# A change to a kernel

A Trainium2 kernel in raw Bass. Each change is traced through the code before it is run; then its result is given, and at the end why.

## The inputs

From the reference program:

~~~python
D_MODEL = 1024
BATCH = 1
SEQ = 512
DEPTH = 1
CHUNK = 64
N_MEM = 256
EPS = 1e-6
ROPE_THETA = 10000.0
NEG = -1e30
A_HEADS = 4
A_DK = 64
A_DV = 2 * A_DK
A_QK_W = A_HEADS * 2 * A_DK
A_WIDTH = A_HEADS * A_DV
Q_BLOCK = 128
B_HEADS = 8
B_DH = 64
B_WIDTH = B_HEADS * B_DH
B_LEFT_CHUNKS = 8
B_MAX_REL = 256
X_HEADS = 4
X_DH = D_MODEL // X_HEADS
D_FF = -(-(8 * D_MODEL) // (3 * 256)) * 256
OFF_QA = 0
OFF_KA = OFF_QA + A_QK_W
OFF_VA = OFF_KA + A_QK_W
OFF_QB = OFF_VA + A_WIDTH
OFF_KB = OFF_QB + B_WIDTH
OFF_VB = OFF_KB + B_WIDTH
OFF_GA = OFF_VB + B_WIDTH
OFF_GB = OFF_GA + D_MODEL
IN_COLS = OFF_GB + D_MODEL
GRID_W = 64
CTX_LEN = 256
D_HYENA = 512
D_GLA = D_MODEL - D_HYENA
GLA_HEADS = 4
GLA_DK = D_GLA // 2
GLA_DV = D_GLA
GLA_HEAD_DK = GLA_DK // GLA_HEADS
GLA_HEAD_DV = GLA_DV // GLA_HEADS
GATE_RANK = 16
GATE_NORMALIZER = 16.0
GLA_CHUNK = 64
SHORT_CONV = 3
FILTER_EMB = 33
FILTER_BANDS = (FILTER_EMB - 1) // 2
FILTER_HIDDEN = 64
FAST_DECAY_PCT = 0.3
def setup_inputs(seed=0):
    out = dict(first_inputs(seed))
    for name, value in second_inputs(seed + 1).items():
        if name != "x":
            out[name + "_2"] = value
    return out
def setup_inputs(seed=0):
    import zlib
    import numpy as np
    out = dict(_drawn_inputs(seed))
    spreads = {}
    factors = {'lam_k1': 3.595,
     'lam_q2': 3.807,
     'rel_bias': 8.0,
     'norm_cross_g': 8.0,
     'norm_mem_g': 6.595,
     'ctx_2': 3.68,
     'c_ctx_2': 4.791,
     'conv_b_2': 3.777,
     'gk_b_fwd_2': 8.0,
     'gk_w_bwd_2': 3.787,
     'gk_b_bwd_2': 8.0,
     'gla_norm_2': 8.0,
     'norm_ffn_g': 5.65,
     'norm_mlp_2': 3.799}
    for name, (base, spread) in spreads.items():
        noise = np.random.default_rng([zlib.crc32(name.encode()), seed]).standard_normal(out[name].shape)
        drawn = base * np.exp(spread * noise) if base else spread * noise
        out[name] = __import__('jax').numpy.asarray(drawn.astype(out[name].dtype))
    for name, factor in factors.items():
        out[name] = (out[name] * factor).astype(out[name].dtype)
    return out
~~~

## The kernel

This version passes the check below. Parts that the changes do not touch are left out, as marked.

~~~python
import collections
from contextlib import ExitStack
import concourse.bass as bass
import numpy as np
from concourse import mybir
ALU = mybir.AluOpType
ACT = mybir.ActivationFunctionType
AX = mybir.AxisListType
F32 = mybir.dt.float32
F32R = mybir.dt.float32r
P = 128
D = 1024
DT = D // P
S = 512
# ... lines 15 to 22 left out
X_HEADS = 4
D_FF = 2816
FT = D_FF // P
# ... lines 26 to 36 left out
EMB, HID = 33, 64
# ... lines 38 to 45 left out
PAIRS = 2
UNFOLD = (("hyp", 6, 0, 2, 8, 0), ("hyp", 10, 1, 3, 2, 1), ("hyp", 7, 6, 4, 3, 4), ("hyp", 11, 7, 5, 6, 5))
# ... lines 48 to 55 stand in the diff
            ("subln_g", 1), ("gla_norm_2", 1), ("hyena_bias_2", 4), ("gk_b_fwd_2", 2),
            ("gk_b_bwd_2", 2), ("c_2", 8), ("c_ctx_2", 8), ("b_ada_2", 48), ("conv_w_2", 36),
# ... lines 58 to 74 left out
class Own:
    def __init__(self, eng, sem):
        self.eng, self.sem, self.n = eng, sem, 0
# ... lines 78 to 80 left out
    def settle(self):
        self.eng.wait_ge(self.sem, self.n)
    def step(self, ins):
        self.mark(ins)
        self.settle()
def build(nc, t, out):
    ctx = ExitStack()
    with ctx:
# ... lines 89 to 96 left out
        def sem(name):
            return ctx.enter_context(nc.semaphore(name))
# ... lines 99 to 108 left out
        acc = place("acc", [P, S])
        tmp = [place(f"tmp{i}", [P, S]) for i in range(4)]
        ident = place("ident", [P, P])
        ones = place("ones", [P, P])
        vec = place("vec", [P, VECS])
        cS = place("cS", [P, DT, 2])
        mod = place("mod", [P, 48, 2])
# ... lines 116 to 122 left out
        ada_part = place("ada_part", [P, S])
        Z = (top[0] + 511) // 512 * 512
        def z(name, kb, shape, dt=F32):
            return place(name, shape, dt, at=Z + int(kb * 1024))
        def hz(name, kb, shape, dt=F32):
            return place(name, shape, dt, at=h_at + int(kb * 1024))
# ... lines 129 to 135 left out
        tok = z("tok", 48, [P, ST, D])
        rope = z("rope", 64, [P, 2, S])
        vecload = z("vecload", 68, [P, 2, P])
        gain_rows = z("gain_rows", 71, [DT, P])
# ... lines 140 to 150 stand in the diff
        attB = [z(f"attB{i}", kb, [P, ST, S]) for i, kb in enumerate((8, 32))]
        pB = [z(f"pB{i}", 96 + 2 * i, [P, S]) for i in range(4)]
# ... lines 153 to 158 left out
        memtok = hz("memtok", 0, [P, 2, D])
        mem_t = [hz(f"mem_t{i}", 8 + i, [P, MEM]) for i in range(2)]
        mem_sq = hz("mem_sq", 10, [P, D])
# ... lines 162 to 173 left out
        ctxtok = z("ctxtok", 88, [P, 2, D])
# ... lines 175 to 231 left out
        yH = hz("yH", 0, [P, DT, S], F32R)
        yL = hz("yL", 16, [P, DT, S], F32R)
        mH = [z(f"mH{i}", 32 * i, [P, DT, S], F32R) for i in range(2)]
        mL = [z(f"mL{i}", 32 * i + 16, [P, DT, S], F32R) for i in range(2)]
        final = z("final", 64, [P, ST, D])
# ... lines 237 to 244 stand in the diff
            v = w.rearrange("(k p) n -> p k n", p=P)[:, k0:k0 + kt, :]
            return lambda i: v[:, :, (i + c0) * P:(i + c0 + 1) * P]
# ... lines 247 to 254 left out
        w_ada = t["w_ada_2"][0].rearrange("(k p) n -> p k n", p=P)
        w_ckv = t["w_ckv"][0]
        gu = t["w_gate_up"][0].rearrange("(k p) n -> p k n", p=P)
# ... lines 258 to 299 left out
        for s_ in stages:
# ... lines 301 to 308 left out
        outs, in_bank, made = 0, {}, collections.Counter()
        parts = [Stage("sa", HT, 2, None), Stage("sb", HT, 2, None, (1, 2, 0))]
        for un in U_:
# ... lines 312 to 325 left out
        def first_u(name):
            return at[name, 0].u
# ... lines 328 to 334 left out
        slab_in = [sem(f"slab_in{i}") for i in range(SLOTS)]
# ... lines 336 to 346 left out
        vec_t, x_t, x_sq, x_c, x_acc, stat_sum, stat_v, stat_r = (
            sem(n) for n in ("vec_t", "x_t", "x_sq", "x_c", "x_acc", "stat_sum",
                             "stat_v", "stat_r"))
        row_kept = sem("row_kept")
        small_ok, rel_moved, r_ok = (sem(n) for n in ("small_ok", "rel_moved", "r_ok"))
        SILU_OK, LAM_EXP = 2, 3
# ... lines 353 to 361 stand in the diff
            ("scored", "maxed", "exped", "normed", "turned", "kept", "pv_done"))
# ... lines 363 to 371 stand in the diff
        mix_high, mem_high, sum_ok, mg_high, o_high, prod_ok, f_high, m_high = (
            sem(n) for n in ("mix_high", "mem_high", "sum_ok", "mg_high", "o_high", "prod_ok", "f_high", "m_high"))
# ... lines 374 to 394 left out
        A_ITEMS, B_ITEMS, C_ITEMS = A_HEADS * ST, B_HEADS * ST, X_HEADS * ST
# ... lines 396 to 398 left out
        def item(g):
            if g < A_ITEMS:
                return "a", g, g // ST, g % ST
            n = g - A_ITEMS
# ... lines 403 to 412 stand in the diff
            k = with_half.index(g)
            return fill_units[k // 2], k % 2
        QUERY_PIECES = (4, 3, 4, 3, 4, 3, 3, 4, 4, 4, 4)
        def cross_some(s_):
            if s_ >= len(QUERY_PIECES):
                return []
            lo = sum(QUERY_PIECES[:s_])
            found = collections.OrderedDict()
            for n in range(lo, lo + QUERY_PIECES[s_]):
# ... lines 422 to 425 left out
        FILL = [(at[name, i], p) for name, i in WEAVE for p in ((0, 1) if name == "hyp" else (None,))]
# ... lines 427 to 429 left out
        PAIR_STEP = [1 + FILL.index((at["uu", HT + k], None)) for k in range(HT)]
        def ended_at(s_):
            un, part = FILL[s_ - 1] if 0 < s_ <= len(FILL) else (None, 0)
            return un if part != 0 else None
        def scaled(n0, k, n):
            return bank((7, 2, 0)[(k - 2) % 3], n) if n0 == 0 and k >= 2 else tmp[k % 3][:, 0:n]
# ... lines 436 to 445 stand in the diff
        @block.sync
# ... lines 447 to 456 stand in the diff
                        sp.wait_ge(low_done, un.u - (SLOTS - 1))
# ... lines 458 to 465 stand in the diff
                if e < SLOTS:
                    load(e, e + 1)
            sp.dma_start(rope[:], t["k_rope"].rearrange("a p s -> p a s")).then_inc(tables_in, 16)
            for k, name in enumerate(("lam_q1", "lam_k1", "lam_q2", "lam_k2")):
                sp.dma_start(lam_parts[:, k, :], t[name][0].partition_broadcast(P)).then_inc(tables_in, 16)
            sp.dma_start(rel_ext[:, 0:REL], t["rel_bias"][0]).then_inc(tables_in, 16)
            load(SLOTS, SLOTS + 2)
            for name, n in VEC_ROWS:
# ... lines 474 to 477 left out
                    src = src.rearrange("a b -> (a b)") if len(src.shape) == 2 else src.rearrange("a b c -> (a b c)")
# ... lines 479 to 488 stand in the diff
                for d, name in enumerate(("gk_w_fwd_2", "gk_w_bwd_2")):
                    at_row = 2 * RANK * f + d * RANK
                    sp.dma_start(gate_raw[at_row:at_row + RANK, d, :], t[name][0]).then_inc(gate_in, 16)
            load(at["ogp", 2].u, first_u("kp"))
            sp.wait_ge(md_ok, 2 * DT)
            sp.dma_start(masks[:], t["k_tri"]).then_inc(gla_in, 16)
            sp.dma_start(reset[:], t["k_reset"]).then_inc(gla_in, 16)
            load(first_u("kp"), len(U_))
            for tt in range(ST):
                if tt % 2:
                    sp.wait_ge(fin_act, tt // 2 + 1)
                else:
                    sp.wait_ge(fin_dve, tt // 2 + 1)
                sp.dma_start(out[0][tt * P:(tt + 1) * P, :], final[:, tt, :]).then_inc(fin_out, 16)
            sp.wait_ge(fin_out, 64)
        @block.gpsimd
        def _(pool):
            pool.memset(ones[:], 1.0).then_inc(const_in, 1)
            for un in U_:
# ... lines 508 to 512 left out
                else:
# ... lines 514 to 519 stand in the diff
                    if un is at[name, i]:
# ... lines 521 to 533 left out
        def _(act):
            own = Own(act, own_a)
            def high(u):
# ... lines 537 to 540 left out
                if u >= SLOTS:
                    act.wait_ge(unit_done, u - SLOTS + 1)
                s_, n = un.stage, width(un.stage)
                if s_.name == "grp":
                    act.activation(quarters(WH[un.slot])[:, :, 0:3, :], three(raw[un.slot]), ACT.Copy).then_inc(high_done, 1)
                    return
                act.activation(WH[un.slot][:, 0:s_.kt, 0:n], raw[un.slot][:, 0:s_.kt, 0:n],
                               ACT.Copy).then_inc(high_done, 1)
# ... lines 549 to 553 left out
            def prep_tile(n0, k, dst):
                act.wait_ge(x_t, n0 + k + 1)
                act.activation(dst, bank(3 + k % 2, MEM), ACT.Copy).then_inc(x_c, 1)
# ... lines 557 to 562 left out
            def side_keep(name, dst):
                act.wait_ge(stat_sum, stat_no[name] + 1)
                act.activation(dst[:], bank(6, MEM), ACT.Copy).then_inc(stat_r, 1)
# ... lines 566 to 602 left out
            act.activation(r[:], bank(7), ACT.Copy).then_inc(r_ok, 1)
# ... lines 604 to 625 left out
            act.activation(cS[:, :, 0], vec[:, VEC_AT["c_2"]:VEC_AT["c_2"] + DT], ACT.Silu).then_inc(small_ok, 1)
            act.activation(cS[:, :, 1], vec[:, VEC_AT["c_ctx_2"]:VEC_AT["c_ctx_2"] + DT], ACT.Silu).then_inc(small_ok, 1)
# ... lines 628 to 631 left out
            def exp_ab(g):
                kind, n, h, qt = item(g)
# ... lines 634 to 646 left out
            def keep_ab(m):
                kind, n, h, qt = item(m)
                act.wait_ge(turned["ab"], m + 1)
                if kind == "a" and h >= 2:
                    act.wait_ge(pv_done["ab"], h - 1)
                if kind == "b" and n >= 1:
                    act.wait_ge(pv_done["ab"], A_HEADS + n // 8)
                dst = (attA if kind == "a" else attB)[h % 2]
                act.activation(dst[:, 0:qt + 1, qt * P:(qt + 1) * P],
                               bank(7, (qt + 1) * P).rearrange("p (t c) -> p t c", c=P),
                               ACT.Copy).then_inc(kept["ab"], 1)
            for g in range(STEPS):
                if g < AB:
                    exp_ab(g)
                un, part = half_at(g)
# ... lines 662 to 669 left out
                if g == AB + 1:
                    act.wait_ge(maxed["ab"], AB)
                    for k in range(4):
                        act.wait_ge(head_n, k + 1)
                        act.activation(yaH[:, k, :], qA[:, k, :], ACT.Copy).then_inc(y_high, 1)
                if g == AB + 2:
                    for k in range(3):
                        act.wait_ge(out_b, k + 1)
                        act.activation(ybH[:, k, :], qB[:, k, :], ACT.Copy).then_inc(y_high, 1)
            act.wait_ge(out_b, 4)
            act.activation(ybH[:, 3, :], qB[:, 3, :], ACT.Copy).then_inc(y_high, 1)
# ... lines 681 to 686 left out
            for i in range(2 * DT):
                j = i // 2 + i % 2 * DT
                act.wait_ge(bank_free, at["gate", j].out + 1)
# ... lines 690 to 696 stand in the diff
                    if k:
                        memory_high(k - 1)
                    act.wait_ge(sum_ok, k + 1)
                    act.activation(mgH[:, k, :], tmp[1 + 2 * (k % 2)][:], ACT.Copy).then_inc(mg_high, 1)
            memory_high(DT - 1)
            root_table()
            side_root("mem", 8)
            def crossed(un):
                if un.i == 0:
                    side_keep("mem", rm)
# ... lines 707 to 720 left out
            def keep_c(m):
                h, qt = m // ST, m % ST
                act.wait_ge(turned["c"], m + 1)
                if h >= 2:
                    act.wait_ge(pv_done["c"], h - 1)
                act.activation(pcT[h % 2][:, :, qt * P:(qt + 1) * P],
                               bank(7, MEM).rearrange("p (t c) -> p t c", c=P), ACT.Copy).then_inc(kept["c"], 1)
            def high_c(h):
                act.wait_ge(pv_done["c"], h + 1)
# ... lines 730 to 732 left out
            for i in range(3):
                high(at["cq", i].u + SLOTS)
            for s_ in range(C_ITEMS + 2):
                if s_ < C_ITEMS:
                    exp_c(s_)
                for un in cross_ended(s_):
                    high(un.u + SLOTS)
# ... lines 740 to 743 left out
            high_c(X_HEADS - 1)
# ... lines 745 to 771 stand in the diff
                if i % 2 == 0:
                    act.wait_ge(bank_free, un.out + 1)
                    act.activation(tmp[i // 2 % 3][:], tmp[i // 2 % 3][:], ACT.Silu).then_inc(silu_done, 1)
# ... lines 775 to 790 stand in the diff
                    act.dma_start(fw[:, 2, :], t["filt_w3_2"][0]).then_inc(filt_in, 16)
                    for k, name in enumerate(("filt_b1_2", "filt_b2_2", "filt_b3_2", "filt_freq_2")):
                        for e in range(2):
                            act.dma_start(fvec[HID * e:HID * e + HID, k:k + 1], t[name].rearrange("a p -> p a")).then_inc(filt_in, 16)
            for i in range(8):
                high(at["dn0", i].u + SLOTS)
                if i == 3:
                    act.dma_start(decay[:], t["k_decay"].rearrange("(t p) c -> p t c", p=P)).then_inc(filt_in, 16)
# ... lines 799 to 801 left out
                if i == 2:
# ... lines 803 to 815 stand in the diff
                    act.wait_ge(ab_done, tt + 1)
                    for j in range(2):
                        ins = act.activation(abH[:, j, tt, :], ab[j][:], ACT.Copy)
# ... lines 819 to 824 left out
            def modulate(n0, shift, dh, tiles=range(DT)):
                for k in tiles:
                    act.wait_ge(md_t, DT + n0 // 2 + k + 1)
                    act.activation(dh[:, k, :], scaled(n0, k, S), ACT.Identity, bias=shift(k)).then_inc(md_h, 1)
            def context_high(tiles):
                for k in tiles:
                    act.activation(cH[:, k, :], ctxT[:, k, :], ACT.Identity, bias=mod[:, k, 1:2]).then_inc(md_h, 1)
            def keep_spec(un, dst):
                if un.i < HT - 1:
                    act.wait_ge(spec_done, (HT - 1) * "ab".index(un.stage.name[1]) + un.i + 1)
                else:
                    high(un.u + SLOTS)
                act.activation(dst, bank(un.bank), ACT.Copy).then_inc(bank_free, 1)
# ... lines 838 to 852 left out
            def soft(g):
# ... lines 854 to 857 left out
                act.activation(a[:], a[:], ACT.Ln, bias=ones[:, 0:1]).then_inc(g_ln, 1)
# ... lines 859 to 874 left out
            def keep_kend(g):
                act.wait_ge(kend_mm, g + 1)
                act.activation(kendT[g][:], bank(7).rearrange("p (t c) -> p t c", c=P), ACT.Copy)
                act.activation(kendcT[g][:], bank(2, MEM).rearrange("p (t c) -> p t c", c=P), ACT.Copy).then_inc(kend_kept, 1)
# ... lines 879 to 894 left out
            def high_Y(k):
                for c, (banks, places) in enumerate(zip(folded(k), ((k, 4 + k), (2 + k, 6 + k)))):
                    act.wait_ge(y_t, PAIRS * k + c + 1)
                    for b, q in zip(banks, places):
                        act.activation(YH[:, q, :], bank(b), ACT.Copy).then_inc(y_h, 1)
            for name, i in (("ogp", 0), ("ogp", 1), ("grp", 0), ("ogp", 2), ("ogp", 3)):
                high(at[name, i].u + SLOTS)
                if (name, i) == ("ogp", 1):
                    act.wait_ge(gate_in, 128)
                    act.activation(gate_w[:], gate_raw[:], ACT.Copy).then_inc(gate_h, 1)
# ... lines 905 to 919 left out
            for s_ in range(len(FILL) + 1):
# ... lines 921 to 929 left out
                if s_ == 8:
                    act.wait_ge(bank_free, at["ogp", 3].out + 1)
                    for k in range(HT):
                        act.activation(og[:, k, :], og[:, k, :], ACT.Silu).then_inc(own_a, 1)
# ... lines 934 to 936 left out
                for tt in range(HT):
                    if TURN_STEP[tt] == s_:
                        act.wait_ge(wt_mm, tt + 1)
                        act.activation(wtH[:, tt, :], bank(5 + tt % 2), ACT.Copy).then_inc(wt_h, 1)
                if un is at["hyp", 3]:
                    high_Y(0)
                if un is at["uu", 1]:
                    act.wait_ge(gh_y, G_HEADS)
                    for k in range(HT):
                        act.activation(yH[:, HT + k, :], og[:, k, :], ACT.Copy).then_inc(og_h, 1)
# ... lines 947 to 950 left out
            for c in range(HT):
                act.wait_ge(yc_ok, c + 1)
                act.activation(yH[:, c, :], tmp[2 + c % 2][:], ACT.Copy).then_inc(yc_h, 1)
# ... lines 954 to 989 left out
        def _(pe):
# ... lines 991 to 1045 left out
            def opening(name, rh, rl, order, ready, group, high_first=None):
                first = [at[name, j] for j in range(group)]
# ... lines 1048 to 1066 left out
            def tiles(n0=0, n=DT):
# ... lines 1068 to 1139 left out
            pe.transpose(ps[:, 4, P:P + n], vecload[0:n, 1, :], ident[0:n, 0:n]).then_inc(vec_t, 1)
# ... lines 1141 to 1179 left out
            def score_ab(g):
                kind, n, h, qt = item(g)
                nk = (qt + 1) * P
                if kind == "a":
                    for i in range(2):
# ... lines 1185 to 1189 left out
                        for o in range(2):
                            half_q = slice(at_q + 64 * o, at_q + 64 * o + 64)
                            for c in range(2):
                                rows = slice(64 * c, 64 * c + 64)
# ... lines 1194 to 1197 left out
                else:
# ... lines 1199 to 1202 left out
                    for o in range(2):
                        half_q = slice(qt * P + 64 * o, qt * P + 64 * o + 64)
                        for e in range(2):
                            rows = slice(64 * e, 64 * e + 64)
# ... lines 1207 to 1211 left out
            def turn_ab(m):
                kind, n, h, qt = item(m)
# ... lines 1214 to 1220 left out
            def weigh_a(h):
# ... lines 1222 to 1227 left out
                ins.then_inc(pv_done["ab"], 1)
            def weigh_b(p):
# ... lines 1230 to 1239 left out
                ins.then_inc(pv_done["ab"], 1)
# ... lines 1241 to 1243 left out
            for g in range(STEPS):
# ... lines 1245 to 1248 left out
                if g in HEAD_STEPS:
# ... lines 1250 to 1253 left out
                    pe.matmul(bank(6), ones[:], tmp[h][:], start=True, stop=True).then_inc(head_mm, 1)
                un, part = half_at(g)
# ... lines 1256 to 1264 left out
            for i in range(2 * DT):
                yh, yl = (ybH, ybL) if i % 2 else (yaH, yaL)
                if i == 0:
                    opening("up", yh, yl, tiles(0, 4), y_ok, 1)
                    continue
                if i == 1:
# ... lines 1271 to 1277 stand in the diff
            pe.wait_ge(tok_rr, 1)
            spread(6, 8, 2).then_inc(stat_sum, 1)
# ... lines 1280 to 1283 left out
            for lo in (0, 4):
                values("mv", tokens("mv", (memH, memL), 2, lo), lo)
# ... lines 1286 to 1302 left out
            def weigh_c(h):
# ... lines 1304 to 1310 left out
                ins.then_inc(pv_done["c"], 1)
# ... lines 1312 to 1343 left out
                    weigh_c(m // ST - 1)
            for un in (co0, co1, co2):
# ... lines 1346 to 1352 stand in the diff
                    piece(un, oH, oL, (6, 7), 6, DT)
                else:
# ... lines 1355 to 1377 stand in the diff
                    pe.wait_ge(filt_in, 16 * 12)
                else:
                    pe.wait_ge(f_sin, i)
                for e in range(2):
                    w, src = (fw[:, i, :], fh[(i - 1) % 2][0:HID, :]) if i else (fw[0:EMB, 0, :], zT[:])
                    ins = pe.matmul(ps[HID * e:HID * e + HID, 6, :], w, src, start=True, stop=True, skip_group_check=True)
                ins.then_inc(f_mm, 1)
            def filter_out(tt):
                if tt == 0:
                    pe.wait_ge(filt_in, 16 * 15)
# ... lines 1388 to 1390 left out
                for o in range(2):
                    for j in range(2):
                        rows = slice(HID * j, HID * j + HID)
                        ins = pe.matmul(ps[64 * o:64 * o + 64, (3, 6)[tt % 2] + j, :],
                                        fh[0][rows, tt * P + 64 * o:tt * P + 64 * o + 64], fout[rows, :],
                                        start=True, stop=True, skip_group_check=True)
                ins.then_inc(f_out, 1)
            pe.wait_ge(small_ok, SILU_OK)
            for i in range(2 * FT):
                if i == 0:
                    opening("gu", hH, hL, tiles(), res["co"], 1)
                    stat("co")
                else:
                    unit(at["gu", i], hH, hL)
# ... lines 1405 to 1413 stand in the diff
                if i in (1, 3, 5):
                    filter_mm(i // 2)
            filter_out(0)
            for i in range(8):
# ... lines 1418 to 1430 stand in the diff
                if i == 1:
                    pe.wait_ge(mod_ok, 1)
                    pe.wait_ge(nsum_ok, HT)
                    for c in range(HT):
                        ins = pe.matmul(ps[:, 5, c:c + 1], nsum[:, c * P:(c + 1) * P], ones[:, 0:1], start=True,
                                        stop=True, skip_group_check=True)
# ... lines 1437 to 1439 left out
            token_sums(acc, 0)
# ... lines 1441 to 1544 left out
            def scores_gla(j):
# ... lines 1546 to 1549 left out
                for d in range(2):
                    g = 2 * d + j
                    for b in range(ST):
                        for n in range(2):
                            c = slice(b * P + n * CHUNK, b * P + (n + 1) * CHUNK)
                            at_c = d * 256 + b * CHUNK
                            for e in range(2):
                                rows = slice(64 * e, 64 * e + 64)
# ... lines 1558 to 1562 left out
            def weigh_gla(j):
# ... lines 1564 to 1572 left out
                for b in range(ST):
                    c = slice(b * P, (b + 1) * P)
                    for d in range(2):
                        g = 2 * d + j
                        for n in (2 * b, 2 * b + 1):
                            tok_rows = slice(64 * (n % 2), 64 * (n % 2) + 64)
                            for e in range(2):
                                rows = slice(64 * e, 64 * e + 64)
# ... lines 1581 to 1719 left out
        def _(dve):
# ... lines 1721 to 1804 left out
            def evict_ab(g):
                un, part = half_at(g)
# ... lines 1807 to 1815 left out
            def max_ab(g):
                kind, n, h, qt = item(g)
# ... lines 1818 to 1832 left out
            def norm_ab(g):
                kind, n, h, qt = item(g)
# ... lines 1835 to 1845 left out
            def keep_out(head):
# ... lines 1847 to 1851 left out
                elif head % 2:
                    dve.wait_ge(pv_done["ab"], A_HEADS + (head - A_HEADS) // 2 + 1)
                    dve.tensor_copy(qB[:, (head - A_HEADS) // 2, :], bank(2)).then_inc(out_b, 1)
            def y_low(k):
                src, yh, yl = (qA, yaH, yaL) if k < 4 else (qB, ybH, ybL)
                dve.wait_ge(y_high, k + 1)
                dve.tensor_tensor(yl[:, k % 4, :], src[:, k % 4, :], yh[:, k % 4, :].bitcast(F32),
                                  ALU.subtract).then_inc(y_ok, 1)
# ... lines 1860 to 1893 left out
            dve.wait_ge(y_ok, DT)
# ... lines 1895 to 1920 left out
            def residual(name, scale=None, g=None, squares=True, done=None, second=None, after=None, ahead=None, hi=None):
                if squares:
                    own.step(dve.memset(acc[:], 0.0))
                def one(un):
# ... lines 1925 to 1952 left out
                    dve.tensor_tensor(acc[:], acc[:], tmp[un.i % 2][:], ALU.add).then_inc(res[done], 1)
# ... lines 1954 to 1958 left out
            dve.wait_ge(stat_r, stat_no["mem"] + 1)
# ... lines 1960 to 1977 left out
            def out_c(h):
                dve.wait_ge(pv_done["c"], h + 1)
# ... lines 1980 to 1994 left out
            out_c(X_HEADS - 1)
            residual("co", g="norm_ffn_g", done="co")
# ... lines 1997 to 2036 stand in the diff
                i = un_i // 2
# ... lines 2038 to 2046 left out
            def filter_rows(un_i):
                tt = un_i // 2
                if un_i % 2 == 0:
                    dve.wait_ge(filt_in, 16 * 15)
# ... lines 2051 to 2069 left out
            residual("dn0", squares=False, after=filter_layer)
            own.step(dve.memset(nsum[:], 0.0))
# ... lines 2072 to 2082 stand in the diff
                                                  vec[:, VEC_AT[name]:VEC_AT[name] + DT], ALU.add, ALU.mult))
            own.settle()
# ... lines 2085 to 2156 left out
            dve.wait_ge(gla_in, 32)
# ... lines 2158 to 2164 left out
            def sums(g):
# ... lines 2166 to 2218 left out
            def conv(un):
# ... lines 2220 to 2223 left out
                dve.wait_ge(conv_t, 1 + (HYP_FIRST + HYP_LAST).index(tile))
# ... lines 2225 to 2242 left out
            def masked(j):
# ... lines 2244 to 2251 left out
                for h in range(2):
                    for e in range(2):
                        rows = slice(64 * e, 64 * e + 64)
# ... lines 2255 to 2475 left out
def kernel(**inputs):
# ... lines 2477 to 2489 left out
    for i, (shape, dtype) in enumerate(_OUTS):
        dt = _mybir.dt.from_np(_np.dtype(dtype))
        outs.append(nc.dram_tensor(f"out_{i}_dram", shape, dt, kind="ExternalOutput").ap())
# ... lines 2493 to 2496 left out
~~~

## The check

Each version is built for the chip and then run in the instruction-level simulator with its race detector on. The run must end, and the outputs must be finite and agree with the reference within bounds. A version can fail by a data race, a semaphore race, a deadlock, NaN or inf, wrong values, a read of memory that it has not written, or a refusal by the build. The simulator fills memory that was never written with NaN and refuses most reads of bytes that still belong to an earlier tile.

## Change 1, to the kernel above

~~~diff
--- before.py
+++ after.py
@@ -48,8 +48,11 @@
 COS_AT, SIN_AT = (0, 1, 8, 2), (4, 5, 3, 6)
 STATE_ORDER = (0, 2, 1, 3)
 SLOTS = 3
-ADA = (("v", 4), ("v", 5), ("p", 0), ("v", 6), ("v", 7), ("p", 1), ("v", 8), ("v", 9), ("p", 2), ("v", 10), ("v", 11), ("p", 3))
-ADA_USES = (("p", 2, 8), ("p", 5, 14), ("s", 0, 17), ("p", 8, 20), ("p", 11, 26), ("s", 1, 29))
+ADA_SETS = 4
+ADA_OPS, ADA_HALVES = 32 * ADA_SETS, 6 * ADA_SETS
+ADA_LAST = (3, 7, 11, 15, 23, 31)
+ADA_TAKEN = (1, 2, 3, 4, 6, 8)
+ADA_SUMS_AT = (10, 17, 24, 32)
 SLAB_KT = 8
 VEC_ROWS = [("norm_mix_g", 8), ("norm_cross_g", 8), ("norm_mem_g", 8), ("norm_ffn_g", 8),
             ("norm_final_g", 8), ("norm_mix_2", 8), ("norm_mlp_2", 8), ("norm_final_2", 8),
@@ -140,11 +143,9 @@
         lam_parts = z("lam_parts", 70, [P, 4, A_DK])
         bias_t = z("bias_t", 80, [P, B_HEADS, S])
         rows = z("rows", 89, [P, S])
-        mod_rows = hz("mod_rows", 0, [8, 8, P])
-        mod_rows2 = hz("mod_rows2", 4, [32, P])
-        ada_sum = ([z(f"ada_sum{i}", 66 + 2 * i, [P, S]) for i in range(3)] + [ada_part]
-                   + [z("ada_sum4", 91, [P, S]), z("ada_sum5", 93, [P, S]), acc, ada_part])
-        ada_w = [z(f"ada_w{i}", kb, [P, DT, S]) for i, kb in enumerate((28, 72))]
+        mod_rows = hz("mod_rows", 0, [16 * ADA_SETS, P])
+        ada_sum = [z(f"ada_sum{i}", kb, [P, S]) for i, kb in enumerate((91, 93, 104))] + [acc, ada_part, tmp[3]]
+        ada_w = [z(f"ada_w{i}", kb, [P, DT // 2, S]) for i, kb in enumerate((72, 80, 28, 36))]
         rel_ext = z("rel_ext", 16, [B_HEADS, 768])
         attA = [z(f"attA{i}", 48 + 8 * i, [P, ST, S]) for i in range(2)]
         pA = [z(f"pA{i}", 64 + 4 * i, [P, 2, S]) for i in range(4)]
@@ -237,8 +238,7 @@
         ps = ctx.enter_context(nc.psum_tensor("ps", [P, 8, S], F32))
         def bank(i, n=S, m=P):
             return ps[0:m, i, 0:n]
-        mod_dram = nc.dram_tensor("mod_rows_dram", (P, D), F32, kind="Internal")
-        mod2_dram = nc.dram_tensor("mod_sums_dram", (8, S), F32, kind="Internal")
+        mod_dram = nc.dram_tensor("mod_sums_dram", (4 * ADA_SETS, S), F32, kind="Internal")
         x_dram = nc.dram_tensor("x_kept_dram", (P, DT, S), F32, kind="Internal")
         bias_dram = nc.dram_tensor("bias_ext", (B_HEADS, 768), F32, kind="Internal")
         def columns(w, k0=0, kt=DT, c0=0):
@@ -353,9 +353,8 @@
         spec_done = sem("spec_done")
         rot_done, rope_r, v_done, sig_done = (
             sem(n) for n in ("rot_done", "rope_r", "v_done", "sig_done"))
-        ada_done, mod_in, mod_mm = (
-            sem(n) for n in ("ada_done", "mod_in", "mod_mm"))
-        ada_in = [sem(f"ada_in{i}") for i in range(2)]
+        ada_done, mod_mm = sem("ada_done"), sem("mod_mm")
+        ada_in = [sem(f"ada_in{i}") for i in range(4)]
         row_out, ada_v = sem("row_out"), sem("ada_v")
         scored, maxed, exped, normed, turned, kept, pv_done = (
             {k: sem(f"{n}_{k}") for k in ("ab", "c")} for n in
@@ -363,9 +362,10 @@
         pv_out = sem("pv_out")
         out_a, out_b = sem("out_a"), sem("out_b")
         head_sq, head_mm, head_v, head_r = (sem(n) for n in ("head_sq", "head_mm", "head_v", "head_r"))
-        y_ok, silu_done, mem_in, own_v, own_a, mod_ok = (
-            sem(n) for n in ("y_ok", "silu_done", "mem_in", "own_v", "own_a", "mod_ok"))
-        ctx_in, gla_in, filt_in = (sem(n) for n in ("ctx_in", "gla_in", "filt_in"))
+        y_ok, silu_done, side_in, own_v, own_a, mod_ok = (
+            sem(n) for n in ("y_ok", "silu_done", "side_in", "own_v", "own_a", "mod_ok"))
+        gla_in, filt_in = sem("gla_in"), sem("filt_in")
+        MEM_IN, CTX_IN = 16, 32
         gate_in, gate_h, gate_ok = (sem("gate_" + n) for n in ("in", "high", "ok"))
         og_h, yc_ok, yc_h = (sem(n) for n in ("og_h", "yc_ok", "yc_h"))
         h_ok, y_high, head_n = sem("h_ok"), sem("y_high"), sem("head_n")
@@ -403,10 +403,13 @@
             return "b", n, n // 8 * 2 + n % 2, n % 8 // 2
         fill_units = [at["qkb", i] for i in range(8)] + [at["gate", i] for i in range(16)]
         with_half = [g for g in range(STEPS) if g not in HEAD_STEPS]
-        def ada_taken(n):
-            if ADA[n][0] == "v":
-                return ada_v, sum(kind == "v" for kind, _ in ADA[:n + 1])
-            return ada_done, [use[:2] for use in ADA_USES].index(("p", n)) + 1
+        def ada_block(h):
+            return (4 + 2 * (h // 6), 5 + 2 * (h // 6), h // 6)[h % 6 // 2]
+        def ada_taken(h):
+            return 8 * (h // 6) + ADA_TAKEN[h % 6]
+        def ada_fetches(i):
+            before, now = (min(ADA_OPS, 9 * (j // 2) - (1 if j % 2 else 6)) for j in (i - 1, i))
+            return [h for h in range(4, ADA_HALVES) if before <= 32 * ((h - 4) // 6) + ADA_LAST[(h - 4) % 6] < now]
         def half_at(g):
             if g not in with_half:
                 return None, 0
@@ -436,10 +439,10 @@
         def folded(k):
             return ((at["uu", HT + k].bank, at["uu", HT + k + 2].bank), (at["uu", k].bank, at["uu", k + 2].bank))
         block = ctx.enter_context(nc.Block())
-        def fetch_ada(eng, n, tiles):
-            at_col = ADA[n][1] * S
-            for k in tiles:
-                eng.dma_start(ada_w[n % 2][:, k:k + 2, :], w_ada[:, k:k + 2, at_col:at_col + S]).then_inc(ada_in[n % 2], 16)
+        def fetch_ada(eng, h):
+            at_col, k0 = ada_block(h) * S, h % 2 * (DT // 2)
+            for k in (0, 2):
+                eng.dma_start(ada_w[h % 4][:, k:k + 2, :], w_ada[:, k0 + k:k0 + k + 2, at_col:at_col + S]).then_inc(ada_in[h % 4], 16)
         CONSTS_IN = 2
         last_un, LAST_BANK = at["m2_3", DT - 1], (at["m2_3", DT - 1].bank, 6)
         token_half = (slice(0, MEM), slice(MEM, S))
@@ -447,10 +450,12 @@
         def _(sp):
             sp.dma_start(ident[:], t["k_square"][0]).then_inc(tok_in, 16)
             sp.dma_start(gain_rows[:], t["norm_mix_g"].rearrange("a (n p) -> (a n) p", p=P)).then_inc(tok_in, 16)
-            def load_ada(n, part):
-                if (n, part) == (0, 0):
+            def load_ada(h):
+                if h == 0:
+                    sp.wait_ge(pv_done["c"], X_HEADS)
+                if h == 2:
                     sp.wait_ge(unit_done, first_u("gu"))
-                fetch_ada(sp, n, (4 * part, 4 * part + 2))
+                fetch_ada(sp, h)
             def load(lo, hi):
                 for un in U_[lo:hi]:
                     if un.u >= SLOTS:
@@ -458,8 +463,8 @@
                     s_ = un.stage
                     dst = wide(raw[un.slot]) if s_.wide else raw[un.slot][:, 0:s_.kt, 0:width(s_)]
                     sp.dma_start(dst, s_.source(un.i)).then_inc(slab_in[un.slot], 16)
-                    if s_.name == "gu" and 0 <= un.i - SLOTS < 4:
-                        load_ada((un.i - SLOTS) // 2, (un.i - SLOTS) % 2)
+                    if s_.name == "gu" and un.i in (0, 1, 3, 4):
+                        load_ada((0, 1, 3, 4).index(un.i))
             for e in range(DT // 2):
                 some = slice(2 * e * P, (2 * e + 2) * P)
                 sp.dma_start(tok[:, :, some], t["x"][0].rearrange("(t p) d -> p t d", p=P)[:, :, some]).then_inc(tok_q[e], 16)
@@ -479,10 +484,10 @@
                 sp.dma_start(vecload[c:c + n, side, :], src.rearrange("(n p) -> n p", p=P)).then_inc(vec_in, 16)
             load(SLOTS + 2, at["up", 3].u)
             sp.wait_ge(unit_done, first_u("up"))
-            sp.dma_start(memtok[:], t["mem"][0].rearrange("(t p) d -> p t d", p=P)).then_inc(mem_in, 16)
+            sp.dma_start(memtok[:], t["mem"][0].rearrange("(t p) d -> p t d", p=P)).then_inc(side_in, 16)
             load(at["up", 3].u, at["cq", 3].u)
             sp.wait_ge(bank_free, first_out("cq"))
-            sp.dma_start(ctxtok[:], t["ctx_2"][0].rearrange("(t p) d -> p t d", p=P)).then_inc(ctx_in, 16)
+            sp.dma_start(ctxtok[:], t["ctx_2"][0].rearrange("(t p) d -> p t d", p=P)).then_inc(side_in, 16)
             load(at["cq", 3].u, at["ogp", 2].u)
             sp.wait_ge(const_in, CONSTS_IN)
             for f in range(4):
@@ -514,6 +519,10 @@
                     pool.tensor_tensor(WL[un.slot][:, 0:s_.kt, 0:n], raw[un.slot][:, 0:s_.kt, 0:n],
                                        WH[un.slot][:, 0:s_.kt, 0:n].bitcast(F32),
                                        ALU.subtract).then_inc(low_done, 1)
+                if s_.name in ("gu", "dn0") and 3 <= un.u - first_u("gu") <= 2 * FT + 1 and (un.u - first_u("gu")) % 2:
+                    p = (un.u - first_u("gu") - 3) // 2
+                    pool.wait_ge(silu_done, 2 * p + 1)
+                    pool.tensor_tensor(tmp[p % 3][:], tmp[p % 3][:], r[:], ALU.mult).then_inc(silu_done, 1)
                 if un is at["qp", 0]:
                     pool.memset(gate_raw[:], 0.0).then_inc(const_in, 1)
                 for n, (name, i, one, two, less, both) in enumerate(UNFOLD):
@@ -690,7 +699,7 @@
                 act.activation(gates[:, j, :], gates[:, j, :], ACT.Sigmoid).then_inc(sig_done, 1)
                 high(at["up", i].u + SLOTS)
                 if i in (4, 6):
-                    act.wait_ge(mem_in, 16)
+                    act.wait_ge(side_in, MEM_IN)
                     side_square(memtok[:, i // 2 - 2, :], mem_sq, 6 + i // 2, 7 + i // 2)
                 if i % 2:
                     k = i // 2
@@ -745,27 +754,19 @@
             def context(un):
                 squared(un, g="norm_ffn_g")
                 if un.i in (3, 5):
-                    act.wait_ge(ctx_in, 16)
+                    act.wait_ge(side_in, CTX_IN)
                     side_square(ctxtok[:, un.i // 2 - 1, :], ctx_sq, 9 + un.i // 2, 10 + un.i // 2)
                 prep_tile(16, un.i, ctxT[:, un.i, :])
             follow("co", context)
             stat("ffn", r)
             side_root("ctx", 10)
             def keep_rows(m):
-                kind, n, _ = ADA_USES[m]
                 if m:
                     act.wait_ge(row_out, 16 * m)
                 act.wait_ge(ada_done, m + 1)
-                if kind == "p":
-                    block = ADA[n][1]
-                    act.activation(rows[:, 0:256], bank(5, 256), ACT.Copy).then_inc(row_kept, 1)
-                    act.wait_ge(row_kept, m + 1)
-                    act.dma_start(mod_dram[:, block * 256:(block + 1) * 256], rows[:, 0:256]).then_inc(row_out, 16)
-                else:
-                    act.activation(rows[:], bank(5), ACT.Copy).then_inc(row_kept, 1)
-                    act.wait_ge(row_kept, m + 1)
-                    act.dma_start(mod2_dram[4 * n:4 * n + 4, :],
-                                  rows[0:97:32, :]).then_inc(row_out, 16)
+                act.activation(rows[:], bank(5), ACT.Copy).then_inc(row_kept, 1)
+                act.wait_ge(row_kept, m + 1)
+                act.dma_start(mod_dram[4 * m:4 * m + 4, :], rows[0:97:32, :]).then_inc(row_out, 16)
             for i in range(2 * FT):
                 un = at["gu", i]
                 high(un.u + SLOTS)
@@ -775,16 +776,14 @@
                 else:
                     act.wait_ge(prod_ok, i // 2 + 1)
                     act.activation(fH[:, i // 2, :], bank(un.bank), ACT.Copy).then_inc(f_high, 1)
-                    n = i // 2
-                    if 2 <= n < len(ADA):
-                        act.wait_ge(*ada_taken(n - 2))
-                        fetch_ada(act, n, range(0, DT, 2))
+                for h in ada_fetches(i):
+                    act.wait_ge(ada_v, ada_taken(h - 4))
+                    fetch_ada(act, h)
                 if i == 3:
                     side_keep("ctx", rc)
-                for m, use in enumerate(ADA_USES):
-                    if use[2] == i - 1:
-                        keep_rows(m)
-                if i == 30:
+                if i - 1 in ADA_SUMS_AT:
+                    keep_rows(ADA_SUMS_AT.index(i - 1))
+                if i == 34:
                     act.dma_start(zT[:], t["k_z"]).then_inc(filt_in, 16)
                     act.dma_start(fw[0:EMB, 0, :], t["filt_w1_2"][0]).then_inc(filt_in, 16)
                     act.dma_start(fw[:, 1, :], t["filt_w2_2"][0]).then_inc(filt_in, 16)
@@ -803,13 +802,8 @@
                     for e in range(2):
                         act.dma_start(fout[HID * e:HID * e + HID, :], t["filt_wout_2"][0][:, e * D_HY:(e + 1) * D_HY]).then_inc(filt_in, 16)
                 if i == 4:
-                    act.wait_ge(row_out, 16 * len(ADA_USES))
-                    act.dma_start(mod_rows2[:], mod2_dram[:, :].rearrange("b (m p) -> (b m) p", p=P)).then_inc(mod_in, 16)
-                    for q in range(2):
-                        for e in range(2):
-                            first = 32 * (2 * q + e)
-                            act.dma_start(mod_rows[:, 4 * e + 2 * q:4 * e + 2 * q + 2, :],
-                                          mod_dram[first:first + 2, :].rearrange("c (m p) -> m c p", p=P)).then_inc(mod_in, 16)
+                    act.wait_ge(row_out, 16 * ADA_SETS)
+                    act.dma_start(mod_rows[:], mod_dram[:, :].rearrange("b (m p) -> (b m) p", p=P)).then_inc(row_out, 16)
             def high_ab(un):
                 if un.i % 2:
                     tt = un.i // 2
@@ -1271,7 +1265,7 @@
                     pe.wait_ge(y_ok, DT)
                 unit(at["up", i], yh, yl)
                 if i == 1:
-                    pe.wait_ge(mem_in, 16)
+                    pe.wait_ge(side_in, MEM_IN)
                 if i % 2:
                     prep_tile(memtok, 2, 8, i // 2)
             opening("out", mgH, mgL, tiles(), res["up"], 1)
@@ -1346,7 +1340,7 @@
                 pe.wait_ge(pv_out, 6)
                 piece(un, oH, oL, (4, 5), 4, DT)
             pe.wait_ge(pv_out, 2 * X_HEADS)
-            pe.wait_ge(ctx_in, 16)
+            pe.wait_ge(side_in, CTX_IN)
             for i in range(DT):
                 un = at["co", i]
                 if i < 3:
@@ -1355,23 +1349,12 @@
                     unit(un, oH, oL)
                 prep_tile(ctxtok, 2, 16, i)
             def ada(m):
-                kind, b, _ = ADA_USES[m]
                 if m:
                     pe.wait_ge(row_kept, m)
-                if kind == "s":
-                    pe.wait_ge(ada_v, 4 * (b + 1))
-                    for j in range(4):
-                        ins = pe.matmul(ps[32 * j:32 * j + 1, 5, :], ones[:, 0:1], ada_sum[4 * b + j][:],
-                                        start=True, stop=True, skip_group_check=True)
-                    ins.then_inc(ada_done, 1)
-                    return
-                pe.wait_ge(ada_in[b % 2], 64 * (b // 2 + 1))
-                for k in range(0, DT, 2):
-                    for q in range(2):
-                        for e in range(2):
-                            j = 32 * (2 * q + e)
-                            ins = pe.matmul(ps[j:j + 2, 5, 0:256], cS[:, k + q, :], ada_w[b % 2][:, k + q, e * 256:(e + 1) * 256],
-                                            start=(k == 0), stop=(k == DT - 2), skip_group_check=True)
+                pe.wait_ge(ada_v, 8 * (m + 1))
+                for j in range(4):
+                    ins = pe.matmul(ps[32 * j:32 * j + 1, 5, :], ones[:, 0:1], ada_sum[(4 * m + j) % 6][:],
+                                    start=True, stop=True, skip_group_check=True)
                 ins.then_inc(ada_done, 1)
             def filter_mm(i):
                 if i == 0:
@@ -1405,9 +1388,8 @@
                 if i == 2:
                     pe.wait_ge(tok_rr, 2)
                     spread(6, 10, 2).then_inc(stat_sum, 1)
-                for m, use in enumerate(ADA_USES):
-                    if use[2] == i:
-                        ada(m)
+                if i in ADA_SUMS_AT:
+                    ada(ADA_SUMS_AT.index(i))
             pe.wait_ge(bank_free, at["gu", 29].out + 1)
             for i in range(8):
                 unit(at["dn0", i], fH[:, 0:8], fL[:, 0:8])
@@ -1418,13 +1400,8 @@
                 unit(at["dn1", i], fH[:, 8:15], fL[:, 8:15])
                 if i in (1, 3, 5):
                     filter_out(i // 2 + 1)
-            pe.wait_ge(mod_in, 80)
-            for c in range(2):
-                for e in range(2):
-                    for q in range(2):
-                        pe.matmul(ps[:, 5, c * 16 + e * 8:c * 16 + e * 8 + 8], mod_rows[:, 4 * e + 2 * q + c, :], ident[0:8, 0:8],
-                                  start=(q == 0), stop=(q == 1), skip_group_check=True)
-            pe.transpose(ps[:, 5, 32:64], mod_rows2[:], ident[0:32, 0:32]).then_inc(mod_mm, 1)
+            pe.wait_ge(row_out, 16 * (ADA_SETS + 1))
+            pe.transpose(ps[:, 5, 0:64], mod_rows[:], ident[0:64, 0:64]).then_inc(mod_mm, 1)
             pe.wait_ge(bank_free, at["gu", 43].out + 1)
             for i in range(8):
                 unit(at["dn2", i], fH[:, 15:22], fL[:, 15:22])
@@ -1997,40 +1974,44 @@
             stat("ffn")
             side_stat(10, 12)
             dve.wait_ge(stat_r, stat_no["ffn"] + 1)
-            def ada_steps(n, lo, hi):
-                if not 0 <= n < len(ADA) or ADA[n][0] != "v":
-                    return
-                if lo == 0:
-                    dve.wait_ge(ada_in[n % 2], 64 * (n // 2 + 1))
-                made = ada_taken(n)[1]
-                if made == 8 and hi == DT:
-                    dve.wait_ge(ada_done, 3)
-                for k in range(lo, hi):
-                    w, c = ada_w[n % 2][:, k, :], cS[:, k, 0:1]
-                    if k == 0:
-                        own.step(dve.tensor_scalar(bank(6), w, c, None, ALU.mult))
-                    elif k < DT - 1:
-                        own.step(dve.scalar_tensor_tensor(bank(6), w, c, bank(6), ALU.mult, ALU.add))
-                    else:
-                        dve.scalar_tensor_tensor(ada_sum[made - 1][:], w, c, bank(6), ALU.mult, ALU.add).then_inc(ada_v, 1)
+            def ada_op(o):
+                s_, j = divmod(o, 32)
+                n, k, c = (j // 8, j % 8, 0) if j < 16 else (2, (j - 16) // 2, j % 2)
+                h, m = 6 * s_ + 2 * n + k // 4, 4 * s_ + n + c
+                if k % 4 == 0 and c == 0:
+                    dve.wait_ge(ada_in[h % 4], 32 * (h // 4 + 1))
+                w, by, sums = ada_w[h % 4][:, k % 4, :], cS[:, k, c:c + 1], bank(6 if c else 4)
+                if k == 0:
+                    own.step(dve.tensor_scalar(sums, w, by, None, ALU.mult))
+                elif k == 3:
+                    dve.scalar_tensor_tensor(sums, w, by, sums, ALU.mult, ALU.add).then_inc(ada_v, 1)
+                    dve.wait_ge(ada_v, 8 * s_ + 2 * n + c + 1)
+                elif k < DT - 1:
+                    own.step(dve.scalar_tensor_tensor(sums, w, by, sums, ALU.mult, ALU.add))
+                else:
+                    if m >= 6:
+                        dve.wait_ge(ada_done, (m - 6) // 4 + 1)
+                    dve.scalar_tensor_tensor(ada_sum[m % 6][:], w, by, sums, ALU.mult, ALU.add).then_inc(ada_v, 1)
+                    dve.wait_ge(ada_v, 8 * s_ + (2 * n + 2 if n < 2 else 7 + c))
+            def ada_ops(lo, hi):
+                for o in range(max(lo, 0), min(hi, ADA_OPS)):
+                    ada_op(o)
             dve.wait_ge(small_ok, SILU_OK)
             for p in range(FT):
                 gate_un, up_un = at["gu", 2 * p], at["gu", 2 * p + 1]
                 dve.wait_ge(unit_done, gate_un.u + 1)
                 dve.tensor_tensor(tmp[p % 3][:], bank(gate_un.bank), r[:], ALU.mult).then_inc(bank_free, 1)
-                ada_steps(p - 2, 3, DT)
+                ada_ops(9 * p - 6, 9 * p - 1)
                 dve.wait_ge(unit_done, up_un.u + 1)
-                own.step(dve.tensor_tensor(bank(up_un.bank), bank(up_un.bank), r[:], ALU.mult))
-                dve.wait_ge(silu_done, p + 1)
+                dve.wait_ge(silu_done, 2 * p + 2)
                 dve.tensor_tensor(bank(up_un.bank), bank(up_un.bank), tmp[p % 3][:], ALU.mult).then_inc(prod_ok, 1)
-                if p == 11:
-                    dve.wait_ge(ada_done, 3)
+                ada_ops(9 * p - 1, 9 * p)
                 dve.wait_ge(f_high, p + 1)
                 rest(bank(up_un.bank), fH[:, p, :], fL[:, p, :]).then_inc(bank_free, 1)
                 taken(up_un)
                 if p == 1:
                     dve.wait_ge(stat_r, stat_no["ctx"] + 1)
-                ada_steps(p - 1, 0, 3)
+                ada_ops(9 * p, 9 * p + 3)
             def filter_layer(un_i):
                 if un_i not in (1, 3, 5):
                     return
@@ -2072,11 +2053,12 @@
             residual("dn1", squares=False, after=filter_rows)
             dve.wait_ge(mod_mm, 1)
             b_ada = vec[:, VEC_AT["b_ada_2"]:VEC_AT["b_ada_2"] + 48]
+            made = ps[:, 5, 0:16 * ADA_SETS].rearrange("p (s j) -> p s j", j=16)
             for c in range(2):
-                dve.tensor_tensor(mod[:, 0:16, c].rearrange("p (b e m) -> p e b m", e=2, m=2),
-                                  ps[:, 5, c * 16:(c + 1) * 16].rearrange("p (e b m) -> p e b m", e=2, m=2),
-                                  b_ada[:, 0:16].rearrange("p (b e m) -> p e b m", e=2, m=2), ALU.add)
-            dve.tensor_tensor(mod[:, 16:48, 0], ps[:, 5, 32:64], b_ada[:, 16:48], ALU.add).then_inc(mod_ok, 1)
+                dve.tensor_tensor(mod[:, 0:16, c].rearrange("p (s j) -> p s j", j=4), made[:, :, 8 + 4 * c:12 + 4 * c],
+                                  b_ada[:, 0:16].rearrange("p (s j) -> p s j", j=4), ALU.add)
+            dve.tensor_tensor(mod[:, 16:48, 0].rearrange("p (s j) -> p s j", j=8), made[:, :, 0:8],
+                              b_ada[:, 16:48].rearrange("p (s j) -> p s j", j=8), ALU.add).then_inc(mod_ok, 1)
             dve.wait_ge(mod_ok, 1)
             for c, (name, m, col) in enumerate((("norm_mix_2", 8, 0), ("norm_mix_2", 8, 1), ("norm_mlp_2", 32, 0))):
                 own.mark(dve.scalar_tensor_tensor(gain[:, c, :], mod[:, m:m + DT, col], 1.0,
~~~

### Trace

1. Hunks, in order.
 - Constants: `ADA` becomes four sets, each of 32 DVE ops and 6 half-block fetches.
 - SBUF: `ada_sum` has six places (91, 93, 104 KB, `acc`, `ada_part`, `tmp[3]`). `ada_w` is four 8 KB buffers at 72, 80, 28, 36. `mod_rows` is [64, P].
 - DRAM: one `mod_dram` of (16, 512).
 - Semaphores: four `ada_in`; `side_in` merges mem and ctx; `mod_in` goes and `row_out` serves it.
 - SP: `load_ada` runs at gu 0, 1, 3, 4, with new waits.
 - Pool: multiplies `tmp[p % 3]` by `r` and increments `silu_done`.
 - ACT: fetches follow `ada_fetches`; rows are kept at i = 11, 18, 25, 33; the filter loads move to 34; one DMA fills `mod_rows`.
 - PE: only ones-matmuls into bank 5, then one 64-row transpose.
 - DVE: `ada_op` in banks 4 and 6; `up*r` is dropped; the `p == 11` wait is dropped; the `mod` assembly is new.

2. Op mapping. For j<16, n = j//8 and k = j%8. Otherwise n=2, k = (j-16)//2, c = j%2. `ada_v` increments in set 0 fall at o = 3, 7, 11, 15, 22, 23, 30, 31, giving 1 to 8. The waits after k=3 are 1, 3, 5, 6, and after k=7 they are 2, 4, 7, 8. These match. `ADA_TAKEN` (1,2,3,4,6,8) is the count at each half's last reader, and `ADA_LAST` (3,7,11,15,23,31) the matching op.

3. Can a fetch overwrite a half still being read? Half h goes to `ada_w[h % 4]`, after `ada_v` reaches `ada_taken(h - 4)`. For h=4 that is 1, the last op on h=0. For h=8 it is `ada_taken(4)` = 6, after both c ops at k=3. Each fetch adds 32 and DVE waits `32 * (h // 4 + 1)`; the previous 32 was waited on before `ada_v` rose. No mixed increments.

4. Can ACT and DVE wait on each other? At ACT i=2p, DVE has issued ops below 9(p-1)+3 = 9p-6 before the gate's `bank_free`. At i=2p+1, ops below 9p-1 precede `prod_ok`. These are exactly the bounds in `ada_fetches`. h=4 is fetched at i=3 (3 < 8) and needed at o=16, in p=2. h=9 (start 44, predecessor's last op 31) has 13 ops of slack, and checkpoints are at most 5 ops apart. Last fetch: h=23 follows op 103 and is used from o=120. No cycle.

5. PE sums. `ada(0)` after unit 10 needs `ada_v` 8; o=31 falls in p=4's first chunk (30..34), needing only unit 8. `ada(1)` after 17: o=63 is in p=7's third chunk, needing unit 15 and `f_high` 8, which ACT gives at i=15. `ada(2)` after 24: o=95 is in p=11's first chunk, unit 22. `ada(3)` after 32: o=127 is in p=14's third chunk, unit 29. `row_kept` m comes at ACT i=11, 18, 25, earlier than each use.

6. Is a sum overwritten while PE still reads it? m=6 takes slot 0 and waits `ada_done` 1; m=8, 9 also wait 1, replacing m=2, 3. m=10 waits 2, m=12 waits 2 (replaces 6), m=14 waits 3 (replaces 8). All match. m=14 is o=126 in p=14, while PE has given the third sum after unit 24. No deadlock.

7. Banks. Does bank 6 collide with the ctx statistics, spread by PE after gu 2 and read by ACT at i=3? Its first ada use is o=17 at p=2, and DVE waits `stat_no["ctx"] + 1` at p=1. Bank 4 is first written at p=0's third chunk. The printed earlier user is `prep_tile(16, 7)`, copied by ACT before its first Silu, which DVE has awaited. The gu bank list is left out, so nothing printed shows a clash there. `filter_out(0)` on banks 3, 4 comes after the gu loop and the filter chain.

8. `silu_done` now has two incrementers. Could ACT's Silu p+1 stand in for Pool's increment p? That Silu waits for gate p+1's `bank_free`, which DVE issues after `wait_ge(silu_done, 2 * p + 2)`. So counts alternate ACT, Pool. Pool multiplies at offsets 3 to 45, p=0 to 21, and 45 is dn0 unit 1. Its `high` is issued by ACT at i=42 before Silu 21, so Pool proceeds. All operands are SBUF, legal for Pool. silu·r·up equals silu·(up·r). `r` was awaited by DVE before p=0.

9. The removed `p == 11` wait protected `ada_sum` at 66..72, evidently from fH or fL column 11 (a range starting at 44). No sum lives there now. By that inference column 14 starts at 72, where `ada_w[0]` lies; its last half h=20 ends at o=107, p=12. `ada_w[1]` at 80 (column 18) ends with h=21 at o=111. Both are consumed in time. The exact fH and fL places are left out.

10. `ada_sum[0]`, `[1]` and `rows` lie in `ctxtok` (88..96). The first sum write is o=7 at p=1, after PE passed co's transposes and ACT its squares, joined through `unit_done` and `silu_done`. `ada_w[0]` is fetched after `pv_done["c"]` 4 rather than after all of co; not every user of 72..88 is printed. h=2, 3 wait `unit_done` of all co. SP reaches the gu 0 load after co's low parts up to co 5, so its new wait is already reachable. The occupant of 104..106 is not printed; pB ends at 104.

11. `side_in`: ctx is issued after `bank_free` reaches `first_out("cq")`, past PE's wait at up 1 and ACT's at up 4 and 6, so value 16 came from mem alone. `row_out`: each store is awaited, then 64, then the load makes 80. The Trainium skill's DMA page asks that a dependent DMA wait on the first one's completion semaphore, and the wait on 64 does so.

12. Layout. DRAM row 4s+j splits into four 128-runs, so PSUM column is 16s+4j+m. Columns 0..7 are blocks 4+2s and 5+2s, mod 16+8s..; columns 8..11 and 12..15 are block s for c = 0, 1, mod 4s... The assembly slices agree, and in=[64,128] with `ident[0:64, 0:64]` gives [128,64]. Each DVE op has at most one PSUM tensor input, within the PSUM page's rule.

13. Every printed count closes. The riskiest new access is the early fetch into 72..88, held by `sp.wait_ge(pv_done["c"], X_HEADS)`; beside it stands bank 4, held by the `silu_done` wait. The remaining doubt is hidden placement, so the forecast is a pass.

Verdict before the run: it passes the check (chance of passing: 77 in 100).

### Result

The version passed the check. It also gave the right result on a Trainium2 chip.

## Why change 1 passed

A near version failed with a data race:

~~~text
PsumBankConflict: PSUM bank conflict (core 0): DVE WRITE(ps) and the earlier PE WRITE(ps) both use PSUM bank 6, partitions 0-31, and nothing orders them: the earlier instruction is PE instruction #2547 and engine DVE is only synchronized with PE instructions through #2521.
Prior Instruction I-6596 :  PE Matmult out=[dt.float32@ps_set+3200:[[4096, 128], [1, 128]]] in=[dt.float32@ident_67_set:[[128, 128], [1, 128]], dt.float32@tok_r_76_set+11:[[12, 128], [0, 128]]] start_tensor_calc=True stop_tensor_calc=True is_transpose=True tile_size=(128, 128) tile_position=(0, 0)  update:S[stat_sum]++1
[cut]
~~~

From that version to this one:

~~~diff
--- before.py
+++ after.py
@@ -1981,10 +1981,10 @@
                 if k % 4 == 0 and c == 0:
                     dve.wait_ge(ada_in[h % 4], 32 * (h // 4 + 1))
-                w, by, sums = ada_w[h % 4][:, k % 4, :], cS[:, k, c:c + 1], bank(4 if c else 6)
+                w, by, sums = ada_w[h % 4][:, k % 4, :], cS[:, k, c:c + 1], bank(6 if c else 4)
                 if k == 0:
                     own.step(dve.tensor_scalar(sums, w, by, None, ALU.mult))
                 elif k == 3:
                     dve.scalar_tensor_tensor(sums, w, by, sums, ALU.mult, ALU.add).then_inc(ada_v, 1)
-                    dve.wait_ge(ada_v, 8 * s_ + (2 * n if n < 2 else 4 + c) + 1)
+                    dve.wait_ge(ada_v, 8 * s_ + 2 * n + c + 1)
                 elif k < DT - 1:
                     own.step(dve.scalar_tensor_tensor(sums, w, by, sums, ALU.mult, ALU.add))
@@ -1993,4 +1993,5 @@
                         dve.wait_ge(ada_done, (m - 6) // 4 + 1)
                     dve.scalar_tensor_tensor(ada_sum[m % 6][:], w, by, sums, ALU.mult, ALU.add).then_inc(ada_v, 1)
+                    dve.wait_ge(ada_v, 8 * s_ + (2 * n + 2 if n < 2 else 7 + c))
             def ada_ops(lo, hi):
                 for o in range(max(lo, 0), min(hi, ADA_OPS)):
~~~

The easiest place to break was bank 6 during the first gate/up pairs. After gu unit 2, PE issues `spread(6, 10, 2)`, whose transposes use bank 6, and ACT copies that bank out in `side_keep("ctx", rc)`, raising `stat_r`. DVE waits for this only at p=1, with `dve.wait_ge(stat_r, stat_no["ctx"] + 1)`.

In this version `bank(6 if c else 4)` sends the c=0 sums to bank 4. Bank 6 is first written at o=17, in p=2, after that wait.

The near version had `bank(4 if c else 6)`. Its o=0 to 2 run at p=0, where DVE has waited only for gu units 0 and 1. The message names PE's write at `ps_set+3200`, which is 6·512+128, reading `tok_r_76_set+11` and updating `stat_sum`: the second transpose of that spread. DVE was synchronized only through PE #2521, against #2547. The DVE instruction is not printed; likely it is the o=0 `tensor_scalar`.

The deciding rule comes from the message, and the Trainium skill's PSUM page agrees: two engines on one bank and quadrant must be ordered. Bank 4's earlier printed user, `prep_tile(16, 7)`, is copied by ACT before its first Silu, which DVE has awaited.

The trace in hindsight. The forecast was right. Step 7 decided it: it placed the ctx statistics in bank 6, found the first ada use of that bank at o=17 in p=2, and named the `stat_r` wait at p=1. The near run confirms that this was a place that mattered. Step 9 rested on an inferred start of 44 for fH or fL, step 10 on unprinted occupants of 72..88 and 104..106, and step 7 on the left-out gu bank list; the simulator's pass shows no conflict there, and the separate chip run gave the right result.

To carry over. When an accumulation moves onto another PSUM bank of a pipelined loop, find the first trip that writes each bank and check that the wait covering its last side user (here the ctx statistics in bank 6) comes before that trip and not one trip later.
